# A change to a kernel

A Trainium2 kernel in Tile. Each change is traced through the code before it is run; then its result is given, and at the end why.

## The inputs

From the reference program:

~~~python
D_MODEL = 1024
BATCH = 1
SEQ = 512
DEPTH = 2
GRID_W = 64
CTX_LEN = 256
N_EVEN = (DEPTH + 1) // 2
N_ODD = DEPTH // 2
S5_WIDTH = D_MODEL // 2
S5_H = 16
S5_GROUPS = S5_WIDTH // S5_H
S5_P = 64
CONV_WIDTH = D_MODEL - S5_WIDTH
CONV_K = 31
IN_EVEN = S5_WIDTH + 2 * CONV_WIDTH
POOL_WINDOWS = (2, 4, 8, 16)
POOL_GROUPS = len(POOL_WINDOWS)
POOL_CH = D_MODEL // POOL_GROUPS
D_FF = 4 * D_MODEL
N_MOD = 6
EPS = 1e-6
DT_MIN = 1e-3
DT_MAX = 1e-1
LAMBDA_RE_MAX = -1e-4
kernel_name = 'hybrid_s5_conformer_pool_dit'
~~~

The reference program's inputs, by name, type and shape:

~~~text
x: float32 [1, 512, 1024]
c: float32 [1, 1024]
ctx: float32 [1, 256, 1024]
c_ctx: float32 [1024]
w_ada: float32 [2, 1024, 6144]
b_ada: float32 [2, 6144]
norm_mix_g: float32 [2, 1024]
norm_mlp_g: float32 [2, 1024]
w_in: float32 [1, 1024, 1536]
w_out: float32 [1, 1024, 1024]
s5_lam_re: float32 [1, 2, 32, 64]
s5_lam_im: float32 [1, 2, 32, 64]
s5_log_step: float32 [1, 2, 32]
s5_b_re: float32 [1, 2, 32, 64, 16]
s5_b_im: float32 [1, 2, 32, 64, 16]
s5_c_re: float32 [1, 2, 32, 16, 64]
s5_c_im: float32 [1, 2, 32, 16, 64]
s5_d: float32 [1, 512]
s5_w_glu: float32 [1, 512, 512]
conv_w: float32 [1, 31, 512]
conv_b: float32 [1, 512]
conv_ln_g: float32 [1, 512]
conv_ln_b: float32 [1, 512]
pool_w: float32 [1, 4, 256, 256]
pool_b: float32 [1, 4, 256]
pool_scale: float32 [1, 1024]
mlp_w1: float32 [2, 1024, 4096]
mlp_w2: float32 [2, 4096, 1024]
final_g: float32 [1024]
~~~

## The kernel

This version passes the check below. Parts that the changes do not touch are left out, as marked.

~~~python
import math
import numpy as np
import concourse.bass as bass
import concourse.tile as tile
from concourse import mybir
F32 = mybir.dt.float32
F32R = mybir.dt.float32r
I32 = mybir.dt.int32
AF = mybir.ActivationFunctionType
OP = mybir.AluOpType
PSUM = bass.MemoryType.PSUM
DRAM = bass.MemoryType.DRAM
D = 1024
L = 512
LC = 256
KT = 8
NG = 32
PH = 16
T = 8
NCH = L // T
NCC = LC // T
NJ = NCH + NCC
FF = 4096
EPS = 1e-6
CONVK = 31
WINS = (2, 4, 8, 16)
NLEV = 8
GQ = 4
NST = NG // GQ
VP = L + 31
X4 = L + 28
SLOT = 544
RING0 = (3, 2, 2)
RING1 = (4, 3, 3)
NTMP = 6
FILL = ("v0", "c0", "v1 v2", "c1 v3", "a2", "c2 a2", "a2", "a3 c3 a3", "")
NREST = (1, 1, 1, 1, 2, 2, 2, 2)
NB = 16
LB = 5
CORD = ((), (), (0,), (1,), (2, 3), (4, 5), (6,), (7,))
SLOTS = dict(e=7, g=4, cv=3)
HALF = (slice(0, L // 2), slice(L // 2, L))
POOLSRC = (slice(0, 264), slice(264, L))
# ... lines 44 to 49 left out
GELU_C = 2.0 * math.sqrt(2.0 / math.pi)
SM = {}
_o = 0
for _n, _w in (("c", 16), ("bada", 96), ("g", 40), ("posr", 32), ("posc", 256), ("cw", 128), ("cv", 12),
               ("pb", 8), ("psc", 8), ("cnt", 32)):
    SM[_n] = (_o, _w)
    _o += _w
SMW = _o
def body(tc, I, out, dbg=None):
    nc = tc.nc
    V, S, G, PE = nc.vector, nc.scalar, nc.gpsimd, nc.tensor
    dma = nc.sync.dma_start
    def tt(e, o, a, b, op):
        e.tensor_tensor(o, a, b, op=op)
    def mul(e, o, a, b):
        e.tensor_tensor(o, a, b, op=OP.mult)
    def add(e, o, a, b):
        e.tensor_tensor(o, a, b, op=OP.add)
    def sub(e, o, a, b):
        e.tensor_tensor(o, a, b, op=OP.subtract)
    def ts(o, a, s1, op0, s2=None, op1=None):
        if s2 is None:
            V.tensor_scalar(o, a, s1, None, op0=op0)
        else:
            V.tensor_scalar(o, a, s1, s2, op0=op0, op1=op1)
    def stt(o, a, s, b, op0, op1):
        V.scalar_tensor_tensor(o, a, s, b, op0=op0, op1=op1)
    def f(ap):
        return ap.bitcast(F32)
    def copy(e, o, a):
        if e is S:
            S.activation(o, a, AF.Copy)
        else:
            e.tensor_copy(o, a)
    def split(o_h, o_l, src, eh, el):
        copy(eh, o_h, src)
        sub(el, o_l, src, f(o_h))
    def mm3(ps, wh, wl, xh, xl, first, last):
        PE.matmul(ps, wh, xh, start=first, stop=False)
        PE.matmul(ps, wh, xl, start=False, stop=False)
        PE.matmul(ps, wl, xh, start=False, stop=last)
    with tc.tile_pool(name="persist", bufs=1) as P, tc.tile_pool(name="ps", bufs=1, space=PSUM) as PS:
        nh = P.tile([128, KT, L], F32R, name="nh")
        nl = P.tile([128, KT, L], F32R, name="nl")
        sm = P.tile([128, SMW], F32, name="sm")
        ident = P.tile([128, 128], F32, name="ident")
        ones = P.tile([128, 128], F32, name="ones")
        mod = P.tile([128, 2, 6, KT], F32, name="mod")
        def smv(n):
            o, w = SM[n]
            return sm[:, o:o + w]
# ... lines 101 to 103 left out
        def rsqrt_small(ps_ap, m, n, scale):
            x = P.tile([128, 4], F32, name="rs_x", tag="rs_x", bufs=2)[:m, :n]
            yi = P.tile([128, 4], I32, name="rs_y", tag="rs_y", bufs=2)[:m, :n]
            t = P.tile([128, 4], F32, name="rs_t", tag="rs_t", bufs=2)[:m, :n]
            y = f(yi)
            ts(x, ps_ap, scale, OP.mult, EPS, OP.add)
            ts(yi, x.bitcast(I32), -0.5, OP.mult, 1597463007.0, OP.add)
            for _ in range(3):
                mul(V, t, y, y)
                stt(t, x, -0.5, t, OP.mult, OP.mult)
                stt(y, t, 1.5, y, OP.add, OP.mult)
            return y
        def blocks(ntok):
            nj = -(-ntok // 128)
            while ntok % nj:
                nj += 1
            return nj, ntok // nj
        def bcast_rsqrt(sums, ntok, dim):
            nj, m = blocks(ntok)
            ps = bank("ps_ms", "m")
            for j in range(nj):
                for i, sq in enumerate(sums):
                    PE.matmul(ps[:m, j:j + 1], sq[:, j * m:(j + 1) * m], ones[:, 0:1], start=i == 0,
                              stop=i == len(sums) - 1)
            y = rsqrt_small(ps[:m, :nj], m, nj, 1.0 / dim)
            dg = tmp("dg")[:m, 0:ntok]
            mul(V, dg.rearrange("p (a b) -> p a b", a=nj), ident[:m, None, :m].to_broadcast([m, nj, m]),
                y[:, :, None].to_broadcast([m, nj, m]))
            pr = bank("ps_r", "m")
            PE.matmul(pr[:, :ntok], ones[:m], dg, start=True, stop=True)
            return pr[:, :ntok]
        def bank(nm, tag):
            return PS.tile([128, 512], F32, name=nm, tag=tag, bufs=dict(s=4, c=2, m=1, n=1)[tag])
        def tmp(nm, n=512, dt=F32):
            return P.tile([128, 512], dt, name=nm, tag="t", bufs=NTMP)[:, :n]
        def htile(nm, shape):
            return P.tile(shape, F32, name=nm, tag="H", bufs=1)
# ... lines 141 to 143 left out
        G.affine_select(out=ident, in_=ident, compare_op=OP.not_equal, fill=1.0, base=0,
                        pattern=[[-1, 128]], channel_multiplier=1)
        class Ring:
            def __init__(self, pool, bufs):
                self.pool, self.bufs = pool, bufs
            def raw(self, src, shape):
                w = self.pool.tile([128] + list(shape), F32, name="wraw", tag="wraw", bufs=self.bufs[0])
                dma(w, src)
                return w
            def get(self, src, shape, eh=S, el=V):
                w = self.raw(src, shape)
                wh = self.pool.tile([128] + list(shape), F32R, name="whi", tag="whi", bufs=self.bufs[1])
                wl = self.pool.tile([128] + list(shape), F32R, name="wlo", tag="wlo", bufs=self.bufs[2])
                split(wh, wl, w, eh, el)
                return wh, wl
        posr = smv("posr").rearrange("p (d r) -> p d r", d=4)
        posc = smv("posc").rearrange("p (d r) -> p d r", d=4)
        def load_x(t):
            for d0 in range(0, KT, 2):
                dma(t[:, d0:d0 + 2], I["xT"][:, d0:d0 + 2])
        def add_pos(e, t, d):
            hv = t[:, d].rearrange("p (r c) -> p r c", r=8)
            pe = posr[:, d, :, None] if d < 4 else posc[:, d - 4, None, :]
            add(e, hv, hv, pe.to_broadcast([128, 8, 64]))
        def sumsq(h, tk):
            n = tk.stop - tk.start
            acc = tmp("acc", n)
            for d in range(KT):
                if d == 0:
                    S.activation(acc, h[:, d, tk], AF.Square)
                else:
                    q = tmp("sq", n)
                    S.activation(q, h[:, d, tk], AF.Square)
                    add(V, acc, acc, q)
            return acc
        def norm_mod(h, tk, a, b):
            acc = sumsq(h, tk)
            n = tk.stop - tk.start
            R = bcast_rsqrt([acc], n, D)
            for d in range(KT):
                t = tmp("tn", n)
                mul(V, t, h[:, d, tk], R)
                yield d, t, a(d), b(d)
        def mlp_norm(h, l, tk):
            for d, t, a, b in norm_mod(h, tk, lambda d: mod[:, l, 4, d:d + 1], lambda d: mod[:, l, 3, d:d + 1]):
                S.activation(t, t, AF.Identity, bias=b, scale=a)
                split(nh[:, d, tk], nl[:, d, tk], t, V, G)
        def mixer0(P0):
            ring = Ring(P0, RING0)
            PG = P0.tile([128, 2, NG, T], F32, name="PG")
            PO = P0.tile([128, 2, NG, T], F32, name="PO")
            ph = P0.tile([128, 2, NLEV, NG], F32, name="ph")
            R8 = P0.tile([128, NG], F32, name="R8")
            EB = P0.tile([128, 2, NG, NB], F32, name="EB")
            Bb = P0.tile([128, 2, NG, PH], F32, name="Bb")
            Cc = P0.tile([128, 2, NG, PH], F32, name="Cc")
            dsk = P0.tile([PH, NG], F32, name="dsk")
            S2 = P0.tile([128, KT, 32], F32, name="S2")
            sel = P0.tile([128, 32], F32, name="sel")
            def w4(nm, tag, dt=F32, n=512):
                w = SLOT if tag == "cv" else 512
                return P0.tile([128, w], dt, name=nm, tag=tag, bufs=SLOTS[tag])[:, :n]
            lre = P0.tile([128, NG], F32, name="lre")
            lim = P0.tile([128, NG], F32, name="lim")
            lst = P0.tile([128, NG], F32, name="lst")
            dma(lst, I["lst"])
            dma(lre, I["lam"][:, 0])
            x0 = htile("x0", [128, KT, L])
            load_x(x0)
            ctx = P0.tile([128, KT, LC], F32, name="ctx", tag="A")
            G.memset(S2, 0.0)
            cs = P0.tile([128, 2, KT], F32, name="cs")
            cT = smv("c").rearrange("p (v k) -> p v k", v=2)
            S.activation(cs, cT, AF.Sigmoid)
            mul(V, S2[:, :, 0:2].rearrange("p k v -> p v k"), cT, cs)
            V.tensor_reduce(sel, ident.rearrange("p (j r) -> p r j", j=4), axis=mybir.AxisListType.X, op=OP.add)
            def ada_half(src):
                r = []
                for i in range(2):
                    w = w4("wah", "g")
                    dma(w.rearrange("p (k m) -> p k m", m=128), src[:, 4 * i:4 * i + 4])
                    r += [w[:, k * 128:k * 128 + 128] for k in range(4)]
                return r
            def ada_full(src):
                w = ring.raw(src, [KT, 128])
                return [w[:, k] for k in range(KT)]
            def ada_pe(srcs, ld, tag="n"):
                n = len(srcs)
                ws = [l(src) for l, src in zip(ld, srcs)]
                def go():
                    ps = bank("ps_ada", tag)
                    for i, w in enumerate(ws):
                        for kt in (0, 2, 4, 6, 1, 3, 5, 7):
                            j = kt // 2
                            PE.matmul(ps[32 * j:32 * j + 32, i * 128:i * 128 + 128], S2[:, kt, :], w[kt],
                                      start=kt % 2 == 0, stop=kt % 2 == 1, tile_position=(0, 32 * j))
                    a = P0.tile([128, 256], F32, name="ada", tag="ada", bufs=1)[:, :n * 128]
                    copy(S, a, ps[:, 0:n * 128])
                    p2 = ps[:, 256:256 + 2 * n]
                    for i in range(n):
                        PE.matmul(p2[:, 2 * i:2 * i + 2], a[:, i * 128:i * 128 + 128], sel[:, 0:2], start=True, stop=True)
                    return p2.rearrange("p (m v) -> p m v", v=2)
                return go
            scr = P0.tile([128, NG * 128], F32, name="scr", tag="U")
            used = [0]
            def small(n=NG, dt=F32):
                r = scr[:, used[0]:used[0] + n]
                used[0] += n
                return r.bitcast(dt) if dt is not F32 else r
            sx = P0.tile([128, 2, L], F32, name="sx", tag="ysb")
            Rs = [small(L), small(LC)]
            def norm_x():
                for d in range(KT):
                    add_pos(EPOS[d], x0, d)
                    if d < 2:
                        S.activation(sx[:, d], x0[:, d], AF.Square)
                    else:
                        q = w4("sq", "cv")
                        S.activation(q, x0[:, d], AF.Square)
                        add(V, sx[:, d % 2], sx[:, d % 2], q)
                copy(S, Rs[0], bcast_rsqrt([sx[:, 0], sx[:, 1]], L, D))
            def norm_c():
                qs = []
                for d in range(0, KT, 2):
                    q = w4("sq", "cv")
                    S.activation(q.rearrange("p (a b) -> p a b", a=2), ctx[:, d:d + 2], AF.Square)
                    if qs:
                        add(G, qs[0], qs[0], q)
                    qs.append(q)
                copy(S, Rs[1], bcast_rsqrt([qs[0][:, 0:LC], qs[0][:, LC:2 * LC]], LC, D))
            Br_, Bi_ = (P0.tile([128, NG * PH], F32, name="Bx", tag="K2", bufs=2) for _ in range(2))
            ux = [bank("ux", "s") for _ in range(4)]
            uc = [bank("uc", "c") for _ in range(2)]
            ab = P0.tile([128, KT, 2, 2], F32, name="ab")
            adas, wus = {}, {}
# ... lines 279 to 291 left out
            def u_ada(d):
                p2 = adas[d]()
                bd = bada[:, 0].rearrange("p (m d) -> p m d", d=KT)[:, 0:2, d, None].to_broadcast([128, 2, 2])
                add(V, ab[:, d], p2, bd)
                ts(ab[:, d, 1], ab[:, d, 1], 1.0, OP.add, gv[:, 0, d:d + 1], OP.mult)
            whl = {}
            def u_mod(src, R, n, d, v, oh, ol):
                t = tmp("tn", n)
                mul(V, t, src, R)
                t2 = tmp("tm", n)
                S.activation(t2.rearrange("p (k c) -> p k c", k=T), t.rearrange("p (c k) -> p k c", k=T),
                             AF.Identity, bias=ab[:, d, 0, v:v + 1], scale=ab[:, d, 1, v:v + 1])
                split(oh, ol, t2, V, G)
            def u_mm(xh, xl, d, dst):
                wh, wl = whl[d]
                for i, ps in enumerate(dst):
                    ks = slice(128 * i, 128 * i + 128)
                    PE.matmul(ps, xh[:, ks], wh, start=d == 0, stop=False)
                    PE.matmul(ps, xh[:, ks], wl, start=False, stop=False)
                    PE.matmul(ps, xl[:, ks], wh, start=False, stop=d == KT - 1)
            def w_step(d):
                whl[d] = w4("wuh", "e", F32R), w4("wul", "e", F32R)
                split(*whl[d], wus[d], S, V)
            def x_step(d):
                u_mod(x0[:, d], Rs[0], L, d, 0, nh[:, d], nl[:, d])
                u_mm(nh[:, d], nl[:, d], d, ux)
            def c_step(d):
                c2 = w4("c2", "cv", F32R)
                ch, cl = c2[:, 0:LC], c2[:, LC:2 * LC]
                u_mod(ctx[:, d], Rs[1], LC, d, 1, ch, cl)
                u_mm(ch, cl, d, uc)
            def expm(x, n, e_out, em_out):
# ... lines 324 to 333 left out
                s = f(ki)
                if e_out is not None:
                    stt(e_out, p, 1.0, s, OP.add, OP.mult)
                if em_out is not None:
                    ts(em_out, s, -1.0, OP.add)
                    mul(V, p, p, s)
                    add(V, em_out, em_out, p)
            def cmul(e, orr, oi, ar, ai, br, bi, t):
                mul(e[0], orr, ar, br)
                mul(e[1], t, ai, bi)
                sub(e[2], orr, orr, t)
                mul(e[3], oi, ar, bi)
                mul(e[4], t, ai, br)
                add(e[5], oi, oi, t)
            dt_, a2, ea, em = small(), small(2 * NG), small(2 * NG), small(2 * NG)
            PW = small(2 * (T + 1) * NG).rearrange("p (r k q) -> p r k q", r=2, q=NG)
            def discretise():
                ts(lre, lre, -1e-4, OP.min)
                expm(lst, NG, dt_, None)
                mul(V, a2[:, 0:NG], lre, dt_)
                ts(a2[:, NG:2 * NG], a2[:, 0:NG], float(T), OP.mult)
                expm(a2, 2 * NG, ea, em)
                V.tensor_copy(R8, ea[:, NG:2 * NG])
                NA = 2 * NG
# ... lines 358 to 387 left out
                mul(V, lmi, ea[:, 0:NG], ph[:, 1, 0])
                mul(V, PW[:, 0, 1], ea[:, 0:NG], ph[:, 0, 0])
                n = 1
                tpw = small(4 * NG)
                while n < T:
                    pr, pi = (PW[:, x, n][:, None, :].to_broadcast([128, n, NG]) for x in (0, 1))
                    cmul([V] * 6, PW[:, 0, n + 1:2 * n + 1], PW[:, 1, n + 1:2 * n + 1], PW[:, 0, 1:n + 1],
                         PW[:, 1, 1:n + 1], pr, pi, tpw[:, :n * NG].rearrange("p (a b) -> p a b", a=n))
                    n *= 2
                den, t1, cfr, cfi = small(), small(), small(), small()
                mul(V, den, lre, lre)
                mul(V, t1, lim, lim)
                add(V, den, den, t1)
                V.reciprocal(den, den)
                mul(V, cfr, lmr, lre)
                mul(V, t1, lmi, lim)
                add(V, cfr, cfr, t1)
                mul(V, cfr, cfr, den)
                mul(V, cfi, lmi, lre)
                mul(V, t1, lmr, lim)
                sub(V, cfi, cfi, t1)
                mul(V, cfi, cfi, den)
                for ri in range(2):
                    copy(S, PG[64:128, ri], PW[64:128, ri, 7::-1, :].rearrange("p a b -> p b a"))
                    copy(S, PG[0:64, ri], PW[0:64, ri, 0:8, :].rearrange("p a b -> p b a"))
                    copy(S, PO[0:64, ri], PW[0:64, ri, 1:9, :].rearrange("p a b -> p b a"))
                    copy(S, PO[64:128, ri], PW[64:128, ri, 8:0:-1, :].rearrange("p a b -> p b a"))
                return cfr, cfi
            def discretise_b(cfr, cfi):
                def bc(ap):
                    return ap[:, :, None].to_broadcast([128, NG, PH])
                def gh(t):
                    return t.rearrange("p (g h) -> p g h", g=NG)
                t = gh(w4("tb", "cv")[:, :512])
                cmul(E_B, Bb[:, 0], Bb[:, 1], gh(Br_), gh(Bi_), bc(cfr), bc(cfi), t)
            def phases():
                te = small(NG * NB // 2)
                G.memset(EB[:, 0, :, 0:1], 1.0)
                G.memset(EB[:, 1, :, 0:1], 0.0)
                n, lv = 1, 1
                while n < NB:
                    pr, pi = (ph[:, x, lv, :, None].to_broadcast([128, NG, n]) for x in (0, 1))
                    cmul(E_EB, EB[:, 0, :, n:2 * n], EB[:, 1, :, n:2 * n], EB[:, 0, :, 0:n], EB[:, 1, :, 0:n], pr, pi,
                         te[:, 0:NG * n].rearrange("p (q m) -> p q m", q=NG))
                    n *= 2
                    lv += 1
            def step_params(st):
                qs = slice(GQ * st, GQ * st + GQ)
                Or = P0.tile([128, GQ, T + 2, PH], F32, name="Or", tag="Or", bufs=2)
                Oi = P0.tile([128, GQ, T + 2, PH], F32, name="Oi", tag="Oi", bufs=2)
                def pk(ap):
                    return ap[:, qs, :, None].to_broadcast([128, GQ, T, PH])
                def hk(ap):
                    return ap[:, qs, None, :].to_broadcast([128, GQ, T, PH])
                def v4(t):
                    return t.rearrange("p (q k h) -> p q k h", q=GQ, k=T)
                gr = w4("gr", "g")
                gi = w4("gi", "g")
                t = v4(w4("tg", "g"))
                cmul(E_G[st], v4(gr), v4(gi), pk(PG[:, 0]), pk(PG[:, 1]), hk(Bb[:, 0]), hk(Bb[:, 1]), t)
                GT = P0.tile([128, GQ, 2, 128], F32, name="GT", tag="GT", bufs=1)
                for qp in range(GQ // 2):
                    ps = bank("ps_g", "m")
                    for q2 in range(2):
                        for ri in range(2):
                            qq = qp * 2 + q2
                            PE.transpose(ps[:, (q2 * 2 + ri) * 128:(q2 * 2 + ri + 1) * 128],
                                         (gr, gi)[ri][:, qq * 128:(qq + 1) * 128], ident)
                    copy(S, GT[:, qp * 2:qp * 2 + 2].rearrange("p a b c -> p (a b c)"), ps)
                Er = P0.tile([128, GQ, NJ], F32, name="Er", tag="Er", bufs=2)
                Ei = P0.tile([128, GQ, NJ], F32, name="Ei", tag="Ei", bufs=2)
                te = w4("te", "g")
                copy(S, Er[:, :, 0:NB], EB[:, 0, qs])
                copy(S, Ei[:, :, 0:NB], EB[:, 1, qs])
                n, lv = NB, LB
                while n < NJ:
                    m = min(n, NJ - n)
                    pr, pi = (ph[:, x, lv, qs][:, :, None].to_broadcast([128, GQ, m]) for x in (0, 1))
                    cmul(E_E[st], Er[:, :, n:n + m], Ei[:, :, n:n + m], Er[:, :, 0:m], Ei[:, :, 0:m], pr, pi,
                         te[:, 0:GQ * m].rearrange("p (q m) -> p q m", q=GQ))
                    n += m
                    lv += 1
                Rt = P0.tile([128, GQ, NJ], F32, name="Rt", tag="Rt", bufs=1)
                G.memset(Rt[:, :, 0:1], 0.0)
                copy(S, Rt[:, :, 1:NJ], R8[:, qs][:, :, None].to_broadcast([128, GQ, NJ - 1]))
                t = v4(w4("to", "g"))
                om = slice(1, T + 1)
                cmul(E_O[st], Or[:, :, om], Oi[:, :, om], pk(PO[:, 0]), pk(PO[:, 1]), hk(Cc[:, 0]), hk(Cc[:, 1]), t)
                S.activation(Oi[:, :, om], Oi[:, :, om], AF.Copy, scale=-1.0)
                for lo, x in ((0, 0), (64, T + 1)):
                    copy(S, Or[lo:lo + 64, :, x], Cc[lo:lo + 64, 0, qs])
                    S.activation(Oi[lo:lo + 64, :, x], Cc[lo:lo + 64, 1, qs], AF.Copy, scale=-1.0)
                kf, kb = bank("ps_k", "m"), bank("ps_k", "n")
                for qq in range(GQ):
                    q = GQ * st + qq
                    for lo, ps, t0 in ((0, kf, 0), (64, kb, 2)):
                        for ri, Ox in ((0, Or), (1, Oi)):
                            PE.matmul(ps[32 * qq:32 * qq + PH, 0:T * PH],
                                      Bb[lo:lo + 64, ri, q],
                                      Ox[lo:lo + 64, qq, t0:t0 + T].rearrange("p a b -> p (a b)"), start=ri == 0,
                                      stop=ri == 1, tile_position=(lo, 32 * qq))
                n = (T - 1) * PH
                stage = P0.tile([PH, GQ, 15 * PH], F32, name="stage", tag="stage", bufs=1)
                for qq in range(GQ):
                    r = slice(32 * qq, 32 * qq + PH)
                    copy(S, stage[:, qq, 0:n], kb[r, 0:n])
                    copy(S, stage[:, qq, n:], kf[r, 0:T * PH])
                    q = GQ * st + qq
                    stt(stage[:, qq, n:n + PH], ident[0:PH, 0:PH], dsk[:, q:q + 1], stage[:, qq, n:n + PH], OP.mult, OP.add)
                    add(V, stage[:, qq, n:n + PH], stage[:, qq, n:n + PH], kb[r, n:n + PH])
                Kt = P0.tile([128, GQ * T * PH], F32, name="Kt", tag="K2", bufs=2).rearrange("p (q m) -> p q m", q=GQ)
                for k in range(T):
                    dma(Kt[16 * k:16 * k + 16], stage[:, :, PH * k:PH * k + T * PH])
                return dict(Or=Or, Oi=Oi, Kt=Kt, GT=GT, Er=Er, Ei=Ei, Rt=Rt)
            def step_main(st, W, ysb):
                q0 = GQ * st
                vs = []
                for ri in range(2):
                    ps = bank("ps_v", "s")
                    for qq in range(GQ):
                        o = ps[:, qq * NJ:(qq + 1) * NJ]
                        g = W["GT"][:, qq, ri]
                        PE.matmul(o[0:64], g[:, 0:64], U[:, q0 + qq, 0:NJ], start=True, stop=True, tile_position=(0, 0))
                        PE.matmul(o[64:128], g[:, 64:128], U[:, q0 + qq, 127:31:-1], start=True, stop=True,
                                  tile_position=(0, 64))
                    vs.append(ps[:, 0:GQ * NJ].rearrange("p (q j) -> p q j", q=GQ))
                def wj(nm, n=NJ):
                    return w4(nm, "e")[:, 0:GQ * n].rearrange("p (q j) -> p q j", q=GQ)
                rr, ri_, tv, tw = wj("rr"), wj("ri"), wj("tv"), wj("tw")
                mul(V, rr, vs[0], W["Er"])
                mul(V, tv, vs[1], W["Ei"])
                add(E_RA[0], rr, rr, tv)
                mul(V, ri_, vs[1], W["Er"])
                mul(V, tw, vs[0], W["Ei"])
                sub(E_RA[1], ri_, ri_, tw)
                def fl(x):
                    return x.rearrange("p q j -> p (q j)")
                V.tensor_tensor_scan(fl(rr), fl(W["Rt"]), fl(rr), initial=0.0, op0=OP.mult, op1=OP.add)
                V.tensor_tensor_scan(fl(ri_), fl(W["Rt"]), fl(ri_), initial=0.0, op0=OP.mult, op1=OP.add)
                js = slice(NCC - 1, NJ - 1)
                sc = []
                for a, b, op, eh in (("Er", "Ei", OP.subtract, E_UA[0]), ("Ei", "Er", OP.add, E_UA[1])):
                    x, y, s_ = wj("ua", NCH), wj("ub", NCH), wj("sc", NCH)
                    mul(E_UM[0], x, W[a][:, :, js], rr[:, :, js])
                    mul(E_UM[1], y, W[b][:, :, js], ri_[:, :, js])
                    tt(eh, s_[0:64], x[0:64], y[0:64], op)
                    tt(eh, s_[64:128, :, NCH - 1::-1], x[64:128], y[64:128], op)
                    sc.append(s_)
                ps = bank("ps_y", "s")
                for i in range(GQ // 2):
                    for x in range(3):
                        for gh in range(2):
                            qq = i * 2 + gh
                            lh = (U[:, q0 + qq, NCC:NJ], sc[0][:, qq], sc[1][:, qq])[x]
                            rh = (W["Kt"][:, qq], W["Or"][:, qq, 1:T + 1].rearrange("p a b -> p (a b)"),
                                  W["Oi"][:, qq, 1:T + 1].rearrange("p a b -> p (a b)"))[x]
                            PE.matmul(ps[64 * gh:64 * gh + 64, i * 128:(i + 1) * 128], lh, rh, start=x == 0,
                                      stop=x == 2, tile_position=(0, 64 * gh))
                ni = GQ // 2
                i0 = (st % (NST // 2)) * ni
                S.activation(ysb[:, :, i0:i0 + ni].rearrange("p k i h -> p i k h"),
                             ps[:, 0:ni * 128].rearrange("p (i k h) -> p i k h", i=ni, k=T), AF.Copy)
            def y_out(bb, ysb):
                xs = [w4("yx", "e"), w4("yx", "e")]
                for k4 in range(2):
                    ps = bank("ps_t", "m")
                    for k in range(4):
                        PE.transpose(ps[:, k * 128:(k + 1) * 128],
                                     ysb[:, k4 * 4 + k].rearrange("p i h -> p (i h)"), ident)
                    for gh in range(2):
                        dst = xs[gh].rearrange("p (c k) -> p k c", k=T)[:, k4 * 4:k4 * 4 + 4]
                        src = ps.rearrange("p (k g c) -> p g k c", k=4, g=2)[:, gh]
                        copy(S, dst, src)
                for gh in range(2):
                    x = xs[gh]
                    t = tmp("ge")
                    S.activation(t, x, AF.Square)
                    ts(t, t, 0.044715, OP.mult, 1.0, OP.add)
                    mul(V, t, t, x)
                    S.activation(t, t, AF.Sigmoid, scale=GELU_C)
                    mul(V, t, t, x)
                    b = 2 * bb + gh
                    split(nh[:, b], nl[:, b], t, V, G)
            def vgt(j):
                pss = []
                for m in range(2):
                    wh, wl = ring.get(I["win_vg"][2 * j + m], [KT, 128], el=E_WL)
                    ps = bank("ps_vg", "c")
                    for kt in range(KT):
                        mm3(ps, wh[:, kt], wl[:, kt], nh[:, kt], nl[:, kt], kt == 0, kt == KT - 1)
                    pss.append(ps)
                sg = w4("sg", "cv")
                S.activation(sg, pss[0], AF.Sigmoid)
                vp = w4("vpad", "cv", n=VP)
                G.memset(vp[:, 0:15], 0.0)
                G.memset(vp[:, L + 15:VP], 0.0)
                mul(V, vp[:, 15:15 + L].rearrange("p (c k) -> p k c", k=T),
                    pss[1].rearrange("p (k c) -> p k c", k=T), sg.rearrange("p (k c) -> p k c", k=T))
                return vp
            def conv(j, vp):
                for cg in range(4):
                    for tap in range(4):
                        dma(x4[32 * tap:32 * tap + 32, cg], vp[32 * cg:32 * cg + 32, tap:tap + X4])
                ps = bank("ps_cv", "c")
                for tg in range(8):
                    for cg in range(4):
                        PE.matmul(ps[32 * cg:32 * cg + 32], CW[:, j, cg, tg], x4[:, cg, 4 * tg:4 * tg + L],
                                  start=tg == 0, stop=tg == 7, tile_position=(0, 32 * cg))
                c = cvt[:, 4 * X4 + j * L:4 * X4 + (j + 1) * L]
                S.activation(c, ps, AF.Identity, bias=cv[:, 0, j:j + 1])
                return c
            def conv_norm(cacc):
                s, t = w4("ln1", "e"), w4("ln2", "e")
                add(G, s, cacc[0], cacc[1])
                add(G, t, cacc[2], cacc[3])
                add(G, s, s, t)
                pm = bank("ps_mu", "n")
                PE.matmul(pm, ones, s, start=True, stop=True)
                mu = w4("mu", "e")
                S.activation(mu, pm, AF.Copy, scale=1.0 / 512)
                for j in range(4):
                    sub(E_LN[j], cacc[j], cacc[j], mu)
                s2 = w4("ln3", "e")
                for j in range(4):
                    if j == 0:
                        S.activation(s2, cacc[j], AF.Square)
                    else:
                        t = w4("ln4", "e")
                        S.activation(t, cacc[j], AF.Square)
                        add(V, s2, s2, t)
                R = bcast_rsqrt([s2], L, 512)
                for j in range(4):
                    xn = cacc[j]
                    mul(V, xn, xn, R)
                    t = w4("ln5", "e")
                    S.activation(t, xn, AF.Sigmoid, bias=cv[:, 2, j:j + 1], scale=cv[:, 1, j:j + 1])
                    S.activation(xn, xn, AF.Identity, bias=cv[:, 2, j:j + 1], scale=cv[:, 1, j:j + 1])
                    mul(V, xn, xn, t)
                    split(nh[:, 4 + j], nl[:, 4 + j], xn, V, G)
            QS = []
            u_load(0)
            u_ada(0)
            norm_x()
            u_load(1)
            w_step(0)
            x_step(0)
            u_ada(1)
            norm_c()
            cf = None
            for d in range(1, KT):
                if d + 1 < KT:
                    u_load(d + 1)
                if 1 < d < KT:
                    u_ada(d)
                w_step(d)
                for i in CORD[d]:
                    c_step(i)
                if d < KT:
                    x_step(d)
                if d == 2:
                    cf = discretise()
                if d == 3:
                    phases()
                    discretise_b(*cf)
            Z = P0.tile([96, NG, T, PH], F32, name="Z", tag="A")
            U = P0.tile([128, NG, 128], F32, name="U", tag="U")
            for i, ps in enumerate(ux):
                for k2 in range(2):
                    copy((V, S)[k2], Z[0:64, :, T - 1 - 2 * i - k2, :],
                         ps[64 * k2:64 * k2 + 64].rearrange("p (g h) -> p g h", g=NG))
            for i, ps in enumerate(uc):
                for k2 in range(4):
                    copy((V, S)[k2 % 2], Z[64:96, :, T - 1 - 4 * i - k2, :],
                         ps[32 * k2:32 * k2 + 32].rearrange("p (g h) -> p g h", g=NG))
            for g5 in range(0, NG, 4):
                ps = bank("ps_u", "smsmsmsm"[g5 // 4])
                for g in range(4):
                    PE.transpose(ps[:, g * 96:(g + 1) * 96], Z[:, g5 + g].rearrange("p k h -> p (k h)"),
                                 ident[0:96, 0:96])
                pv = ps[:, 0:384].rearrange("p (g j) -> p g j", g=4)
                us = U[:, g5:g5 + 4]
                copy(S, us[:, :, NCC:128], pv)
                copy(V, us[:, :, 0:NCC], pv[:, :, NCH:NJ])
            CW = htile("CW", [128, 4, 4, 8, 32])
            cvt = P0.tile([128, 4 * X4 + 4 * L], F32, name="cvt", tag="A")
            x4 = cvt[:, 0:4 * X4].rearrange("p (c t) -> p c t", c=4)
            cw = smv("cw").rearrange("p (j x) -> p j x", j=4)
            for j in range(4):
                mul(G, CW[:, j].rearrange("p a b c -> p (a b) c"), cw[:, j, :, None].to_broadcast([128, 32, 32]),
                    sel[:, None, :].to_broadcast([128, 32, 32]))
            def ada_rest(m, d):
                p2 = ada_pe([I["wada0b"][m - 2, d], I["wada0b"][m - 2, d + 1]], (ada_full, ada_full), "c")()
                add(V, mod[:, 0, m, d:d + 2], p2[:, :, 0], bada[:, 0, m * KT + d:m * KT + d + 2])
            rest = [(m, d) for m in (2, 3, 4) for d in range(0, KT, 2)]
            cacc = []
            vps = []
            def fill(what):
                for x in what.split():
                    if x[0] == "v":
                        vps.append(vgt(int(x[1])))
                    elif x[0] == "c":
                        cacc.append(conv(int(x[1]), vps[int(x[1])]))
                    else:
                        for _ in range(int(x[1])):
                            ada_rest(*rest.pop(0))
            for st in range(2):
                QS.append(step_params(st))
            for st in range(NST):
                if st % (NST // 2) == 0:
                    ysb = P0.tile([128, T, 8, PH], F32, name="ysb", tag="ysb", bufs=1)
                step_main(st, QS[st], ysb)
                if st + 2 < NST:
                    QS.append(step_params(st + 2))
                fill(FILL[st])
                if st % (NST // 2) == NST // 2 - 1:
                    y_out(st // (NST // 2), ysb)
            fill(FILL[NST])
            ts(mod[:, 0, 4], mod[:, 0, 4], 1.0, OP.add)
            mul(V, mod[:, 0, 4], mod[:, 0, 4], gv[:, 1])
            conv_norm(cacc)
            glu = []
            for j in range(4):
                wh, wl = ring.get(I["wglu"][j], [4, 128])
                ps = bank("ps_gl", "c")
                for kt in range(4):
                    mm3(ps, wh[:, kt], wl[:, kt], nh[:, kt], nl[:, kt], kt == 0, kt == 3)
                sg = w4("glu", "e")
                S.activation(sg, ps, AF.Sigmoid)
                glu.append(sg)
            for j in range(4):
                y = tmp("yg")
                add(V, y, f(nh[:, j]), f(nl[:, j]))
                mul(V, y, y, glu[j])
                split(nh[:, j], nl[:, j], y, V, G)
            h = htile("h", [128, KT, L])
            load_x(h)
            for d in range(KT):
                add_pos(G, h, d)
            for tk in HALF:
                n = tk.stop - tk.start
                for d in range(KT):
                    ps = bank("ps_o", "sc"[d % 2])[:, :n]
                    for part in (1, 0):
                        wh, wl = ring.get(I["wout"][d, part], [4, 128])
                        for kt in range(4):
                            x = 4 * part + kt
                            mm3(ps, wh[:, kt], wl[:, kt], nh[:, x, tk], nl[:, x, tk],
                                part == 1 and kt == 0, part == 0 and kt == 3)
                    stt(h[:, d, tk], ps, mod[:, 0, 2, d:d + 1], h[:, d, tk], OP.mult, OP.add)
                if tk is HALF[0]:
                    mlp_norm(h, 0, tk)
            return h
        with tc.tile_pool(name="pre", bufs=1) as P0:
            EPOS = (V, V, V, G, V, V, V, G)
            E_G = [[V] * 6] * NST
            E_E = [[V] * 6] * NST
            E_O = [[G] * 6] * NST
            E_RA = [V, G]
            E_B = [G] * 6
            E_EB = [V] * 6
            E_PH = [V] * 6
            E_UM = [V, V]
            E_UA = [G, G]
            E_WL = V
            E_LN = [V, V, V, V]
            h = mixer0(P0)
        if dbg is not None and "dbg_h0" in dbg:
            dma(dbg["dbg_h0"], h)
        if dbg is not None and "stop0" in dbg:
            return
        with tc.tile_pool(name="main", bufs=1, reuse_waits="tile") as M:
            crow = M.tile([128, D], F32, name="crow", tag="junk")
            csil = M.tile([128, D], F32, name="csil")
            ring = Ring(M, RING1)
            jobs = []
            def ada_dve(l, m, d, idx):
                w = ring.raw(I["wadaT"][idx], [D])
                junk = M.tile([128, D], F32, name="junk", tag="junk", bufs=1)
                r = M.tile([128, 1], F32, name="adr", tag="adr", bufs=4)
                V.scalar_tensor_tensor(junk, w, 1.0, csil, op0=OP.mult, op1=OP.mult, accum_out=r)
                ts(mod[:, l, m, d:d + 1], r, bada[:, l, m * KT + d:m * KT + d + 1], OP.add)
            def run_jobs(n):
                for _ in range(n):
                    if jobs:
                        jobs.pop(0)()
            def big(nm, shape, dt=F32R):
                return M.tile([128, 8 * 528], dt, name=nm, tag=nm[:2], bufs=2)[:, 0:math.prod(shape)].rearrange(
                    "p (%s) -> p %s" % ((" ".join("abcdef"[:len(shape)]),) * 2),
                    **dict(zip("abcdef", shape)))
            hid = {}
            def up(l, q, tk=slice(0, L)):
# ... lines 779 to 782 left out
                for i in range(8):
                    wh, wl = ring.get(I["w1"][l, q * 8 + i], [KT, 128])
                    ps = bank("ps_1", "sc"[i % 2])[:, :n]
                    for kt in range(KT):
                        mm3(ps, wh[:, kt], wl[:, kt], nh[:, kt, tk], nl[:, kt, tk], kt == 0, kt == KT - 1)
                    t = M.tile([128, 512], F32, name="rl", tag="rl", bufs=3)[:, :n]
# ... lines 789 to 792 left out
            def down(l, q, tk=slice(0, L)):
                n = tk.stop - tk.start
                hh, hl = hid[q]
                for d in range(KT):
                    wh, wl = ring.get(I["w2"][l, q, d], [8, 128])
                    ps = bank("ps_2", "sc"[d % 2])[:, :n]
                    for i in range(8):
                        mm3(ps, wh[:, i], wl[:, i], hh[:, i, tk], hl[:, i, tk], i == 0, i == 7)
                    stt(h[:, d, tk], ps, mod[:, l, 5, d:d + 1], h[:, d, tk], OP.mult, OP.add)
                    run_jobs(1)
            def mlp_mid(l):
                hidden_order = ((up, 1), (down, 0), (up, 2), (down, 1), (up, 3), (down, 2))
                for fn, q in hidden_order:
                    fn(l, q)
                    if fn is down:
                        del hid[q]
            def fin_sc(l, m, gi):
                ts(mod[:, l, m], mod[:, l, m], 1.0, OP.add)
                mul(V, mod[:, l, m], mod[:, l, m], gv[:, gi])
            gs = M.tile([128, 2, KT], F32, name="gs")
            def fin_pool():
                mul(V, gs[:, 0], mod[:, 1, 2], smv("psc"))
                mul(V, gs[:, 1], gs[:, 0], smv("pb"))
            mlp_norm(h, 0, HALF[1])
            up(0, 0, HALF[0])
            up(0, 0, HALF[1])
            dma(crow, I["crow"].to_broadcast([128, D]))
            S.activation(csil, crow, AF.Sigmoid)
            mul(V, csil, csil, crow)
# ... lines 822 to 834 left out
            def pool_half(src_tk, tk):
                n = tk.stop - tk.start
                for d, t, a, b in norm_mod(h, src_tk, lambda d: mod[:, 1, 1, d:d + 1], lambda d: mod[:, 1, 0, d:d + 1]):
# ... lines 838 to 846 left out
                    while w < win:
                        width -= w
                        nxt = M.tile([128, 272], F32, name="xs", tag="xs", bufs=4)[:, :width]
# ... lines 850 to 854 left out
                    stt(y, cur, 1.0 / win, x0, OP.mult, OP.subtract)
                    ne, o = (left, 0) if tk.start == 0 else (right, n - right)
                    if ne:
                        tm = M.tile([128, 8], F32, name="pe", tag="pe", bufs=2)[:, :ne]
                        mul(V, tm, cur[:, o:o + ne], edge(gi, 0 if tk.start == 0 else 1, ne, cnt))
                        sub(V, y[:, o:o + ne], tm, x0[:, o:o + ne])
                    split(nh[:, d, tk], nl[:, d, tk], y, V, G)
                for gi in range(4):
                    wh, wl = pw[:, 0, gi], pw[:, 1, gi]
                    for m in range(2):
                        d = 2 * gi + m
                        ps = bank("ps_p", "mn"[d % 2])[:, :n]
                        for k2 in range(2):
                            mm3(ps, wh[:, m, k2], wl[:, m, k2], nh[:, 2 * gi + k2, tk], nl[:, 2 * gi + k2, tk],
                                k2 == 0, k2 == 1)
                        stt(h[:, d, tk], ps, gs[:, 0, d:d + 1], h[:, d, tk], OP.mult, OP.add)
            E_P = [V] * KT
# ... lines 872 to 881 left out
            for tk in HALF:
# ... lines 883 to 885 left out
                R = bcast_rsqrt([acc], n, D)
# ... lines 887 to 890 left out
EDGE = {0: (0, 0, 0), 1: (1, 3, 0), 2: (4, 8, 0), 3: (11, 19, 0)}
def edge(gi, side, n, cnt):
    base = EDGE[gi][side]
    return cnt[:, base:base + n]
def edge_table():
    tab = np.zeros(32, np.float32)
    for gi, win in enumerate(WINS):
        left = win // 2
        right = win - 1 - left
        for t in range(left):
            tab[EDGE[gi][0] + t] = 1.0 / (min(t + right, L - 1) - max(t - left, 0) + 1)
        for i in range(right):
            t = L - right + i
            tab[EDGE[gi][1] + i] = 1.0 / (min(t + right, L - 1) - max(t - left, 0) + 1)
    return tab
def pos_tables():
    quarter = D // 4
    omega = (1.0 / (10000.0 ** (np.arange(quarter, dtype=np.float32) / quarter))).astype(np.float32)
    def emb(n):
        ang = np.arange(n, dtype=np.float32)[:, None] * omega[None, :]
        e = np.concatenate([np.sin(ang), np.cos(ang)], axis=-1).astype(np.float32)
        return np.ascontiguousarray(e.T.reshape(4, 128, n).transpose(1, 0, 2)).reshape(128, 4 * n)
    return emb(8), emb(64)
def layout(inp):
    a = {k: np.asarray(v) for k, v in inp.items()}
    X = {}
    def feat(v):
        return v.reshape(-1, 128).T
# ... lines 919 to 922 left out
    parts = {
# ... lines 924 to 927 left out
        "posr": posr, "posc": posc,
        "cw": np.pad(a["conv_w"][0], ((0, 1), (0, 0))).reshape(8, 4, 4, 4, 32).transpose(1, 4, 2, 3, 0).reshape(128, 128),
        "cv": np.concatenate([feat(a["conv_b"][0]), feat(a["conv_ln_g"][0]), feat(a["conv_ln_b"][0])], axis=1),
        "pb": feat(a["pool_b"][0].reshape(-1)), "psc": feat(a["pool_scale"][0]),
        "cnt": np.broadcast_to(edge_table()[None], (128, 32)),
    }
    X["sm"] = np.concatenate([parts[n] for n in SM], axis=1)
# ... lines 935 to 940 left out
    win = a["w_in"][0]
    wu = win[:, :512].reshape(KT, 128, NG, PH)[:, :, perm]
    X["win_u"] = wu.reshape(KT, 128, 512)
    wv = win[:, 512:].reshape(KT, 128, 2, 4, 128)
# ... lines 945 to 947 left out
    def lanes(v):
        return v[0][:, perm].transpose(0, 2, 1).reshape(128, NG)
    X["lam"] = np.stack([lanes(a["s5_lam_re"]), lanes(a["s5_lam_im"])], axis=1)
    ls = a["s5_log_step"][0][:, perm]
    X["lst"] = np.broadcast_to(ls[:, None, :], (2, 64, NG)).reshape(128, NG)
    def bl(v):
        return v[0][:, perm].transpose(0, 2, 1, 3).reshape(128, NG * PH)
    def cl(v):
        return v[0][:, perm].transpose(0, 3, 1, 2).reshape(128, NG, PH)
    X["B"] = np.stack([bl(a["s5_b_re"]), bl(a["s5_b_im"])], axis=1)
    X["C"] = np.stack([cl(a["s5_c_re"]), cl(a["s5_c_im"])], axis=1)
    dg = a["s5_d"][0].reshape(NG, PH)[perm]
    X["dsk"] = dg.T
    X["pw"] = a["pool_w"][0].reshape(4, 2, 128, 2, 128).transpose(0, 2, 3, 1, 4)
# ... lines 962 to 964 left out
def kernel(**inputs):
# ... lines 966 to 969 left out
    X = layout(inputs)
    arrays, aps = {}, {}
    for name, v in X.items():
        arrays[f"in_{name}"] = v
        aps[name] = nc.dram_tensor(f"in_{name}", v.shape, mybir.dt.from_np(v.dtype), kind="ExternalInput").ap()
    o = nc.dram_tensor("out_0", (128, KT, L), F32, kind="ExternalOutput").ap()
# ... lines 976 to 981 left out
~~~

## The check

Each version is built for the chip and then run in the instruction-level simulator with its race detector on. The run must end, and the outputs must be finite and agree with the reference within bounds. A version can fail by a data race, a semaphore race, a deadlock, NaN or inf, wrong values, a read of memory that it has not written, or a refusal by the build. The simulator fills memory that was never written with NaN and refuses most reads of bytes that still belong to an earlier tile. Tile gives a tile its slot at its first write; tiles of one tag take their slots in the order in which the code first writes them, while other ready work may be reordered; a deadlock over slots is found when the kernel is built. The race detector takes semaphore waits and drains, with what follows from them, as order. Queue order serves between TensorE's matmuls and transposes, except in the row-tile case below; on another engine it does not order a compute instruction's write after an earlier compute instruction's read, whatever the distance. It also counts as data races, when nothing orders them, two engines on one PSUM bank and 32-partition quadrant, reads included; two matmuls from different row tiles of one tiling mode into one bank and quadrant; and two Pool instructions in which different Q7 cores both read or both write the same 16 partitions, the cores being counted from each operand's start partition. A wait on an engine's compute instruction covers its earlier compute instructions. Most reads of SBUF or PSUM bytes last written under another tensor's name are refused, padding included.

## Change 1, to the kernel above

~~~diff
--- before.py
+++ after.py
@@ -433,8 +433,13 @@
                     lv += 1
             def step_params(st):
                 qs = slice(GQ * st, GQ * st + GQ)
-                Or = P0.tile([128, GQ, T + 2, PH], F32, name="Or", tag="Or", bufs=2)
-                Oi = P0.tile([128, GQ, T + 2, PH], F32, name="Oi", tag="Oi", bufs=2)
+                if st % 3 == 2:
+                    Or, Oi = (hslice(2 * CWN + i * OW, OW).rearrange("p (q t h) -> p q t h", q=GQ, t=T + 2) for i in range(2))
+                    Kt = hslice(2 * CWN + 2 * OW, GQ * T * PH)
+                else:
+                    Or, Oi = (P0.tile([128, GQ, T + 2, PH], F32, name=n, tag=n, bufs=2) for n in ("Or", "Oi"))
+                    Kt = P0.tile([128, GQ * T * PH], F32, name="Kt", tag="K2", bufs=2)
+                Kt = Kt.rearrange("p (q m) -> p q m", q=GQ)
                 def pk(ap):
                     return ap[:, qs, :, None].to_broadcast([128, GQ, T, PH])
                 def hk(ap):
@@ -495,7 +500,6 @@
                     q = GQ * st + qq
                     stt(stage[:, qq, n:n + PH], ident[0:PH, 0:PH], dsk[:, q:q + 1], stage[:, qq, n:n + PH], OP.mult, OP.add)
                     add(V, stage[:, qq, n:n + PH], stage[:, qq, n:n + PH], kb[r, n:n + PH])
-                Kt = P0.tile([128, GQ * T * PH], F32, name="Kt", tag="K2", bufs=2).rearrange("p (q m) -> p q m", q=GQ)
                 for k in range(T):
                     dma(Kt[16 * k:16 * k + 16], stage[:, :, PH * k:PH * k + T * PH])
                 return dict(Or=Or, Oi=Oi, Kt=Kt, GT=GT, Er=Er, Ei=Ei, Rt=Rt)
@@ -550,7 +554,7 @@
             def y_out(bb, ysb):
                 xs = [w4("yx", "e"), w4("yx", "e")]
                 for k4 in range(2):
-                    ps = bank("ps_t", "m")
+                    ps = bank("ps_t", "s")
                     for k in range(4):
                         PE.transpose(ps[:, k * 128:(k + 1) * 128],
                                      ysb[:, k4 * 4 + k].rearrange("p i h -> p (i h)"), ident)
@@ -588,10 +592,13 @@
                 for cg in range(4):
                     for tap in range(4):
                         dma(x4[32 * tap:32 * tap + 32, cg], vp[32 * cg:32 * cg + 32, tap:tap + X4])
+                CW = hslice(j % 2 * CWN, CWN).rearrange("p (a b c) -> p a b c", a=4, b=8)
+                mul(G, CW.rearrange("p a b c -> p (a b) c"), cw[:, j, :, None].to_broadcast([128, 32, 32]),
+                    sel[:, None, :].to_broadcast([128, 32, 32]))
                 ps = bank("ps_cv", "c")
                 for tg in range(8):
                     for cg in range(4):
-                        PE.matmul(ps[32 * cg:32 * cg + 32], CW[:, j, cg, tg], x4[:, cg, 4 * tg:4 * tg + L],
+                        PE.matmul(ps[32 * cg:32 * cg + 32], CW[:, cg, tg], x4[:, cg, 4 * tg:4 * tg + L],
                                   start=tg == 0, stop=tg == 7, tile_position=(0, 32 * cg))
                 c = cvt[:, 4 * X4 + j * L:4 * X4 + (j + 1) * L]
                 S.activation(c, ps, AF.Identity, bias=cv[:, 0, j:j + 1])
@@ -668,13 +675,14 @@
                 us = U[:, g5:g5 + 4]
                 copy(S, us[:, :, NCC:128], pv)
                 copy(V, us[:, :, 0:NCC], pv[:, :, NCH:NJ])
-            CW = htile("CW", [128, 4, 4, 8, 32])
+            hx = htile("hx", [128, KT * L])
+            CWN = 4 * 8 * 32
+            OW = GQ * (T + 2) * PH
+            def hslice(o, n):
+                return hx[:, o:o + n]
             cvt = P0.tile([128, 4 * X4 + 4 * L], F32, name="cvt", tag="A")
             x4 = cvt[:, 0:4 * X4].rearrange("p (c t) -> p c t", c=4)
             cw = smv("cw").rearrange("p (j x) -> p j x", j=4)
-            for j in range(4):
-                mul(G, CW[:, j].rearrange("p a b c -> p (a b) c"), cw[:, j, :, None].to_broadcast([128, 32, 32]),
-                    sel[:, None, :].to_broadcast([128, 32, 32]))
             def ada_rest(m, d):
                 p2 = ada_pe([I["wada0b"][m - 2, d], I["wada0b"][m - 2, d + 1]], (ada_full, ada_full), "c")()
                 add(V, mod[:, 0, m, d:d + 2], p2[:, :, 0], bada[:, 0, m * KT + d:m * KT + d + 2])
@@ -690,14 +698,14 @@
                     else:
                         for _ in range(int(x[1])):
                             ada_rest(*rest.pop(0))
-            for st in range(2):
+            for st in range(3):
                 QS.append(step_params(st))
             for st in range(NST):
                 if st % (NST // 2) == 0:
                     ysb = P0.tile([128, T, 8, PH], F32, name="ysb", tag="ysb", bufs=1)
                 step_main(st, QS[st], ysb)
-                if st + 2 < NST:
-                    QS.append(step_params(st + 2))
+                if st + 3 < NST:
+                    QS.append(step_params(st + 3))
                 fill(FILL[st])
                 if st % (NST // 2) == NST // 2 - 1:
                     y_out(st // (NST // 2), ysb)
~~~

### Trace

1. The hunks in order.
- `step_params`: for `st % 3 == 2`, `Or`, `Oi` and `Kt` become slices of `hx`. Otherwise they stay tags "Or", "Oi", "K2" with bufs=2.
- The later `Kt = P0.tile(...)` line goes; its call moves up and the first write stays the `dma(Kt[16 * k:...])`.
- `y_out`: `ps_t` moves from PSUM tag "m" (1 buf) to tag "s" (4 bufs).
- `conv`: `CW` is built per call by GpSimd in `hslice(j % 2 * CWN, CWN)`; the matmul index drops `j`.
- `CW = htile(...)` becomes `hx = htile("hx", [128, KT * L])`, tag "H"; the four early `mul(G, CW[:, j]...)` go.
- The prologue runs `step_params` for 0, 1, 2 instead of 0, 1; the look-ahead becomes `st + 3`.

2. Layout of `hx`. It has 4096 columns, 16384 bytes per partition, as old `CW` (4·4·8·32 = 4096) and `x0`. `CWN` = 1024, `OW` = 4·10·16 = 640. `CW` takes 0:1024 and 1024:2048, `Or` 2048:2688, `Oi` 2688:3328, `Kt` 3328:3840. The ranges are disjoint and end below 4096. No pool grows.

3. Who writes the `hx` slices before they are read? The `cmul` writes `Or[:, :, om]`, t = 1..8, on 128 partitions. The copies write t = 0 on partitions 0:64 and t = 9 on 64:128. The `ps_k` matmuls read t = 0:8 on 0:64 and t = 2:10 on 64:128; `step_main` reads t = 1:9. All of these are written. `Kt` receives 8 DMAs of 16 partitions, covering 128. `CW` is written whole by the `mul` just before its matmuls. `hx` takes the "H" slot at its first write, in `step_params(2)`, after `x0`'s last reader `x_step(7)`, which depends on nothing later. No unwritten byte is read.

4. Slots for `Or`, `Oi`, `Kt` with three steps in flight.
- Prologue: step 0 slot A, step 1 slot B, step 2 `hx`.
- After `step_main(0)`: step 3 takes A. After `step_main(1)`: step 4 takes B.
- After `step_main(2)`: step 5 rewrites `hx`, behind the reads of `ps_y` for step 2 on the same tile.
- Steps 6 and 7 follow `step_main(3)` and `step_main(4)`.
"K2" first holds `Br_` and `Bi_`, released after `discretise_b`. These three buffers have the third place that the deeper look-ahead needs.

5. The other per-step tiles keep their counts: `GT` bufs=1, `Rt` bufs=1, `Er` and `Ei` bufs=2. Their last readers are in `step_main`: `g = W["GT"][:, qq, ri]` in the `ps_v` matmuls, `mul(E_UM[1], y, W[b][:, :, js], ...)` for `W["Er"]`, and the scans for `W["Rt"]`.
So `GT` of step 1 waits for `ps_v` of `step_main(0)`, and `GT` of step 2 waits for `ps_v` of `step_main(1)`. `Er` of step 2 waits for the `E_UM` multiplies of `step_main(0)`. All three writers now stand in the code before `step_main(0)`. Since ready work may be reordered, this alone is not a deadlock. The question is whether a waiting writer holds a slot that the awaited reader needs.

6. Tag "m", one bank, first written in code order. Each `step_params` writes `ps_g` (qp 0), `ps_g` (qp 1), then `kf`. Steady order in code: `step_main(s)`, then `ps_g`, `ps_g`, `kf` of step s+3. `ps_g` of step p is written by `PE.transpose` and released only by `copy(S, GT[:, qp * 2:...], ps)`, which needs the `GT` slot, which needs `ps_v` of `step_main(p-1)`.
Prologue chain: `ps_g`(0), `kf`(0), `ps_g`(1). `GT`(1) needs `ps_v`(0), which needs `GT`(0), `U` and an "s" bank. Then `kf`(1), `ps_g`(2). `GT`(2) needs `ps_v`(1). `step_main` uses no "m" tile, so that tag alone closes no loop.

7. Tag "s", four banks, code order: v0a, v0b, y0, v1a, v1b, y1, v2a, v2b, y2, v3a, v3b, y3, then the two new `ps_t` tiles t0, t1, then v4a. `ps_v`(1) must follow y0's first write. y0 needs `U`, `Kt`(0), from `kf`(0), which precedes `ps_g`(1). In general `GT`(p) needs `ps_v`(p-1), which needs y(p-2), which needs `Kt`(p-2) from `kf`(p-2), earlier in "m" order than `ps_g`(p). The chain runs backwards to step 0.

8. Why `ps_t` matters. In code, `step_params(6)` now comes before `y_out(0)`. `ps_g`(6) needs `GT`(6), `ps_v`(5), so y4, whose copy needs the second `ysb`, which needs the transposes of `y_out(0)`. On "m" those would stand behind `ps_g`(6) and `kf`(6), a cycle. On "s" they stand between y3 and v4a, and need only free banks: v3a and v3b release after the VectorE multiplies, y3 after its `ysb` copy. `bank("ps_t", "s")` closes this for PSUM.

9. `y_out(0)` also needs two "e" tiles and `nh[:, 0:4]`. In this phase "e" is used only by `step_main` and `y_out`, in unchanged order. `split(nh[:, b], ...)` follows the reads of `vgt(0..3)`, which use "c", "cv" and the ring. `vgt` needs `ps_vg` on "c", ordered with `ps_cv` and `ps_ada`. `conv` needs `CW`: does its write wait on a step? It touches `hx` columns below 2048 only. Even with whole-tile ordering, c1 (FILL[3]) follows in code the step-5 writes of `Or` and `Kt`. `Kt`(5) needs `kf`(5), `GT`(5), `ps_v`(4), which follows the first write of t1. The transposes t0, t1 need only `ysb` and a bank; their copies need `xs`, whose "e" slots come from `step_main(3)`: ten tiles over seven slots, all released within it. Nothing there needs c1 or `nh`. `step_main(4)` then needs `xs` released or the five other slots; `rr`..`tw` take four, and `xs` is released by `mul(V, t, t, x)` before the split. No cycle forms, though "t" tiles wait on `vgt(3)`, and only `y_out(1)` needs them next.

10. Tag "g", four slots: `gr`, `gi`, `tg`, `te`, `to` per step. `te`(p) is first written after `Ei`(p) has a slot, i.e. after `step_main(p-2)`. `gr`(p+1) follows `to`(p) in tag order. `step_main(p-2)` needs only params up to p-2, and `GT`(p-1) needs `ps_v`(p-2). All arrows point to lower steps. `Rt`(p) holds nothing while it waits for scan p-1. Tag "n": `kb`(p) is released by the `stage` copies and the `add(V, ...)` that reads `kb[r, n:n + PH]`; `stage` by the `Kt` DMAs, whose slot is free after y(p-3), per step 4.

11. `CW` reuse: j = 2 rewrites 0:1024 after the matmuls of conv 0, a cross-engine dependency on one tile that Tile guards with a semaphore. Values equal the old `CW[:, j]`: same expression, shape [128, 32, 32], SBUF operands legal for GpSimd. Its neighbours on GpSimd, `G.memset(vp...)` and the `cmul`, start at partition 0; the `E_UA` operations at partition 64 are old and already mix with such work on other tiles. `h` takes "H" after `step_main(5)` and conv 3 (FILL[7]), all earlier in code.

12. Weighing. No unwritten read, overflow or index fault appears. The riskiest place is the single-slot `GT` written three steps ahead while `ps_g` holds the only "m" bank; the cycle through `ysb` is closed by `ps = bank("ps_t", "s")`, and `kf` precedes the next `ps_g` in tag order. A residual risk is a build-time deadlock from scheduler order. The forecast is a pass.

Verdict before the run: it passes the check (chance of passing: 72 in 100).

### Result

The version passed the check.

## Why change 1 passed

A near version deadlocked:

~~~text
DeadlockException: Deadlock detected!
Tile h_3329 (needed by I-3330, InstDMACopy from kernel.py::163) is waiting for a slot of tag 'H' of pool 'persist' (bufs=1); all of that tag's slots are held by hx_986.
Tile Rt_1854 (needed by I-1855, InstMemset from kernel.py::476) is waiting for a slot of tag 'Rt' (without tag= or offset=, a tile's tag is its name) of pool 'pre' (bufs=1); all of that tag's slots are held by Rt_1642.
Tile Ei_2132 (needed by I-2135, InstActivation from kernel.py::81) is waiting for a slot of tag 'Ei' (without tag= or offset=, a tile's tag is its name) of pool 'pre' (bufs=2); all of that tag's slots are held by Ei_1620, Ei_1832.
[cut]
~~~

From that version to this one:

~~~diff
--- before.py
+++ after.py
@@ -555,5 +555,5 @@
                 xs = [w4("yx", "e"), w4("yx", "e")]
                 for k4 in range(2):
-                    ps = bank("ps_t", "m")
+                    ps = bank("ps_t", "s")
                     for k in range(4):
                         PE.transpose(ps[:, k * 128:(k + 1) * 128],
~~~

The risk is a slot cycle. With look-ahead `st + 3`, `step_params(6)` stands before `y_out(0)`. The deciding rule is the check's: tiles of one tag are first written in code order.

With `bank("ps_t", "m")` (one bank), `ps_t` queues behind `ps_g` and `kf` of step 6. `kf` reads `Or`, whose `cmul` uses `to`. In tag "g", `to` follows `te`, whose first write reads `Ei` of step 6. With bufs=2, that slot is freed by the multiplies of `step_main(4)`. Its `rr`, `tv`, `ri_`, `tw` follow the two `yx` tiles in tag "e", and `yx` is first written by `copy(S, dst, src)` from `ps_t`. That closes the cycle.

The message fits: `Ei_2132` (likely step 6) waits on `Ei_1620` and `Ei_1832` (likely steps 4, 5). `Rt_1854` waits on `Rt_1642`, whose scans never run. `h_3329` waiting on `hx_986` is a consequence.

`ps = bank("ps_t", "s")` puts the transposes after `ps_y` of step 3, needing only `ysb` and banks that `step_main(3)` releases.

The original kernel also had "m" there. `st + 2` protected it: only `step_params(5)` preceded `y_out(0)`, its "m" tiles needing `step_main(3)` and the `ps_v` matmuls of step 4, which take no "e" tile.

The simulator pass settles nothing about the chip.

The trace in hindsight. Step 8 named the right line through a wrong link. "so y4, whose copy needs the second `ysb`", and step 12's "the cycle through `ysb`", are false as the cause: `ps_v`(5) needs only y4's first write and free banks. The link from `ps_g`(6) through `GT`(6) to `ps_v`(5) is true: its second bank is missing because `ps_v`(4) holds two banks until the multiplies of step 4 have run. The cycle runs through tag "e": `rr` of step 4 follows `yx`, which needs `ps_t`. The `Rt` and `Ei` waits likely show step 4 stuck before its scans.

Step 9: "`y_out(0)` also needs ... `nh[:, 0:4]`" is false; `b = 2 * bb + gh` gives `nh[:, 0:2]`.

Step 4's release of `Br_`, `Bi_` rested on left-out lines; step 11's GpSimd neighbours closed on old behaviour. The result settles these and the scheduler-order doubt, for the simulator.

To carry over. When a change deepens the look-ahead of a software pipeline in Tile, list for every tag, PSUM and SBUF, the code order of first writes around each periodic epilogue. Check whether a tile that now stands earlier in a one-slot tag waits on a step whose scratch tiles queue behind that epilogue.
